# A change to a kernel

A Trainium2 kernel in raw Bass. Each change is traced through the code before it is run; then its result is given, and at the end why.

## The inputs

From the reference program:

~~~python
D_MODEL = 2048
BATCH = 1
SEQ = 256
DEPTH = 1
DEC_BATCH = 8
DEC_SEQ = 4
PAST_LEN = 256
PAGE_SIZE = 128
GDN_HEADS = 8
GDN_DK = 128
GDN_DV = 128
GDN_CONV = 4
GDN_CHUNK = 64
GDN_QK_W = GDN_HEADS * GDN_DK
GDN_V_W = GDN_HEADS * GDN_DV
DSA_HEADS = 8
DSA_KV_HEADS = 2
DSA_HEAD_DIM = 128
IDX_HEADS = 8
IDX_DIM = 64
IDX_SCALE = IDX_HEADS ** -0.5 * IDX_DIM ** -0.5
DSA_TOPK = 256
Q_BLOCK = 128
ROPE_THETA = 500000.0
ROPE_FRACTION = 4
D_FF = 5632
FFN_CONV = 3
NORM_EPS = 1e-6
kernel_name = "hybrid_gdn_dsa_convffn_decode_step"
~~~

The reference program's inputs, by name, type and shape:

~~~text
x_prompt: float32 [1, 256, 2048]
x_sample: float32 [8, 4, 2048]
c_prompt: float32 [1, 2048]
c_sample: float32 [8, 2048]
cache_k: float32 [1, 20, 128, 2, 128]
cache_v: float32 [1, 20, 128, 2, 128]
cache_idx_k: float32 [1, 20, 128, 64]
page_table: int32 [8, 2]
state_gdn: float32 [1, 8, 8, 128, 128]
state_gdn_conv: float32 [1, 8, 3, 3072]
state_ffn_conv: float32 [1, 8, 2, 11264]
w_ada: float32 [1, 2048, 12288]
b_ada: float32 [1, 12288]
g_norm1: float32 [1, 2048]
w_in: float32 [1, 2048, 10328]
w_gdn_conv: float32 [1, 4, 3072]
a_log: float32 [1, 8]
dt_bias: float32 [1, 8]
g_gdn_norm: float32 [1, 128]
w_gdn_out: float32 [1, 1024, 2048]
w_dsa_out: float32 [1, 1024, 2048]
w_o: float32 [1, 2048, 2048]
g_norm2: float32 [1, 2048]
w_up: float32 [1, 2048, 11264]
w_ffn_conv: float32 [1, 3, 11264]
b_ffn_conv: float32 [1, 11264]
w_down: float32 [1, 5632, 2048]
g_final: float32 [2048]
~~~

## The kernel

This version passes the check below. Parts that the changes do not touch are left out, as marked.

~~~python
from contextlib import ExitStack
import numpy as np
import concourse.bass as bass
from concourse import mybir
P = 128
D_MODEL, SEQ, DB, TS = 2048, 256, 8, 4
PAGE, PAST, NPOOL = 128, 256, 20
H, DK, CONV = 8, 128, 4
QH, KV, HD = 8, 2, 128
IH, ID = 8, 64
D_FF, FCONV = 5632, 3
ROPE_THETA, EPS = 500000.0, 1e-6
NS = DB * TS
N = SEQ + NS
NC = 1 + DB
NCP = NC + NC % 2
KT = D_MODEL // P
KS, CT = 4, 2
SLOT = KS * CT * P
RAW, RAW_I, RAW_M, RAW_A = 8, 6, 7, 4
RING, RING_I, RING_M, RING_A = 4, 3, 2, 2
QKV_T, Z_T, DSA_T = 3 * H, H, 16
# ... lines 23 to 25 left out
HB = 4
# ... lines 27 to 34 left out
V_BADA = 0
V_G1 = V_BADA + 6 * KT
# ... lines 37 to 42 left out
V_ALL = V_GN + 1
PHASES = [("ada1", 2 * KT // CT * (KT // KS)), ("small", KT // KS), ("dsa", DSA_T // CT * (KT // KS)), ("z", Z_T // CT * (KT // KS)),
          ("qkv", QKV_T // CT * (KT // KS)), ("ada2", 4 * KT // CT * (KT // KS)),
          ("out", (KT // CT) * (2 * (KT // KS) + 2 * (H // KS))), ("wo", KT // CT * (KT // KS)),
          ("ffn", NCH * 2 * FC // CT * (KT // KS) + (NCH - 1) * KT // CT), ("last", KT // CT)]
BASE = {}
_b = 0
for _n, _c in PHASES:
# ... lines 51 to 57 stand in the diff
LO_TILE = (12, 13, 14, 15, 10, 11, 8, 9)
# ... lines 59 to 66 stand in the diff
    n, s = divmod(j, KT // KS)
    if N_DSA <= n < N_Z:
# ... lines 69 to 78 stand in the diff
KIND = [(k, FILL[:j].count(k)) for j, k in enumerate(FILL)]
TB = 2
AK, AS = KS // TB, KT * TB // KS
D_AT = [j for j, (k, _) in enumerate(KIND) if k == "D"]
A_LAST = [j for j, (k, i) in enumerate(KIND) if k == "A" and i % AS == AS - 1]
TURN_AT = {a + 1: g for g, a in enumerate(A_LAST)}
# ... lines 85 to 91 stand in the diff
HALVES = (0, P // 2)
NPAIR, QST = H // 2, 22
NPOS = NPAIR * PST + NTAIL
QUAD_POS = [1 + i * (NPAIR * PST - 2) // (2 * QST) for i in range(2 * QST)]
def fill_gaps():
    w = {"A": 4 * CT * P, "D": 24 * N}
    total, at, gaps = sum(w[k] for k in FILL), 0, [[] for _ in range(NPOS)]
# ... lines 99 to 105 left out
def quad_at(p):
    return divmod(QUAD_POS.index(p), QST) if p in QUAD_POS else None
def mix_slot(j):
    kind, i = KIND[j]
    if kind == "A":
        return BASE["ada2"] + TB * (KT // KS) * (i // AS) + i % AS // TB
# ... lines 112 to 117 stand in the diff
_b = BASE["ffn"]
for _n, (_c, _k) in enumerate(SUPERS):
    BASE[f"up{_n}"] = _b
    _b += _k * 2 * FC // CT * (KT // KS)
    BASE[f"dn{_n}"] = _b
# ... lines 123 to 129 left out
def ffn_slots():
    per, up_of = 4 * (KT // KS) + KT // CT, (0, KT // KS, 2 * (KT // KS) + KT // CT, 3 * (KT // KS) + KT // CT)
    out = []
    for first, count in SUPERS:
# ... lines 134 to 211 left out
def decoder_step(nc, A, O):
    f32, f32r, i32 = mybir.dt.float32, mybir.dt.float32r, mybir.dt.int32
    ALU, ACT, AX = mybir.AluOpType, mybir.ActivationFunctionType, mybir.AxisListType
    ds = bass.ds
    ctx = ExitStack()
    with ctx:
        base0 = ((nc.sbuf_base + 31) // 32) * 32
        class Place:
            def __init__(self, at):
                self.at = at
            def take(self, name, shape, dt=f32):
                size = 4 * int(np.prod(shape[1:]))
                t = nc.alloc_sbuf_tensor_at(name, shape, dt, offset=self.at)
                self.at += (size + 31) // 32 * 32
                return t
# ... lines 227 to 230 left out
        for name, size in CONST_SIZE.items():
# ... lines 232 to 236 left out
        ident, ones = cv["ident"], cv["ones"]
# ... lines 238 to 245 left out
        vec = fixed.take("vec", [P, V_ALL])
        ada = fixed.take("ada", [P, 6 * KT, NC])
        c_f = fixed.take("c_f", [P, KT, NCP])
# ... lines 249 to 251 left out
        h_hi = fixed.take("h_hi", [P, KT, N], f32r)
        h_lo = fixed.take("h_lo", [P, KT, N], f32r)
# ... lines 254 to 265 left out
        raw, rest, w_hi = three(raw_a, raw_b, raw_c), three(rest_a, rest_b, rest_c), three(hi_a, hi_b, hi_c)
        rest_at = fixed.at
# ... lines 268 to 271 left out
        pd = Place(rest_at).take("pd", [P, KT, N])
# ... lines 273 to 276 left out
        cond_2 = (cond_t, cond_u)
        qkv = pl.take("qkv", [P, QKV_T, N])
# ... lines 279 to 333 left out
        tp = Place(tail_at)
# ... lines 335 to 343 left out
        amul = np_.take("amul", [P, KT, NC])
# ... lines 345 to 347 left out
        tt = gp.take("tt", [P, 8, P])
        dec = Place(gp.at).take("dec", [P, 4, P])
        x_p = gp.take("x_p", [P, 4, P])
# ... lines 351 to 367 stand in the diff
        ttc = gq.take("ttc", [P, 8, BL])
        b_c = r_1[:, 0, :].rearrange("p (c n) -> p c n", c=4)
        nv_1 = gq.take("nv_1", [P, 2, P])
        gs = Place(dead_at)
        kv_s = gs.take("kv_s", [P, 2, P])
        kq_b = gq.take("kq_b", [P, 4, DB, 2 * TS])
# ... lines 374 to 390 left out
        NT = 2 * H + 2
# ... lines 392 to 408 left out
        mix = Place(qkv_at + 2 * H * N * 4).take("mix_hi", [P, KT, N], f32r)
# ... lines 410 to 424 left out
        bank = [ctx.enter_context(nc.psum_tensor(f"bank{i}", [P, 512], f32)) for i in range(8)]
        hs_p = bank[2][:, :].rearrange("p (k n) -> p k n", k=KT)
        def sem(name):
            return ctx.enter_context(nc.semaphore(name))
        raw_in = [sem(f"raw_in{i}") for i in range(RAW)]
        raw_free = [sem(f"raw_free{i}") for i in range(RAW)]
        hi_ready = sem("hi_ready")
        lo_ready = sem("lo_ready")
        ring_free = sem("ring_free")
        cond_cp = sem("cond_cp")
        cond_done = sem("cond_done")
        grp_free = [sem(f"grp_free{i}") for i in range(4)]
        c_in = sem("c_in")
        const_in, x_in, out_done = sem("const_in"), sem("x_in"), sem("out_done")
# ... lines 439 to 441 left out
        xr_ready, sq_sum = sem("xr_ready"), sem("sq_sum")
        x_in2 = sem("x_in2")
        h_t, h_hi_ready, h_lo_ready = sem("h_t"), sem("h_hi_ready"), sem("h_lo_ready")
        hs_t, hs_hi, hs_lo = sem("hs_t"), sem("hs_hi"), sem("hs_lo")
        conv_w, conv_y, conv_used, conv_z = sem("conv_w"), sem("conv_y"), sem("conv_used"), sem("conv_z")
        small_done = sem("small_done")
        row_dve, row_act = sem("row_dve"), sem("row_act")
        G = {n: sem("gdn_" + n) for n in (
            "pe rq tr sq ssq ln rowm e dec kend nv t bt xs us s1c r1 o rs root on ot og oh ol spout").split()}
        Q = {n: sem("quad_" + n) for n in "pe kqv e dec nv t bt xs ksc r us o rs root on up og oh ol".split()}
        sin, sout = [sem("quad_sin0"), sem("quad_sin1")], [sem("quad_sout0"), sem("quad_sout1")]
# ... lines 453 to 456 left out
        ada_free, pd_done, mix_part, mix_cast = sem("ada_free"), sem("pd_done"), sem("mix_part"), sem("mix_cast")
        X = {n: sem("dsa_" + n) for n in (
            "load raw rot rotd v l8 iwt iwd sw idx rel acc iqm sidx srel ssc newk ikl kvl vt vtd clr qm "
            "s m p pn pt ptm pts o on ot end outd").split()}
        g_sig, mix_done = sem("g_sig"), sem("mix_done")
        x_done = sem("x_done")
# ... lines 463 to 469 stand in the diff
                                   ("up0", 16, 2), ("dn0", 8, 2), ("up1", 16, 2), ("dn1", 8, 2), ("up2", 12, 2), ("dn2", 8, 2)):
            gbase[name] = list(used)
            for s_ in range(sets):
                used[s_] += (groups - s_ + sets - 1) // sets
# ... lines 474 to 485 stand in the diff
            if name == "go":
                j, per_j = 2 * g + 1, 2 * per
            elif name == f"dn{len(SUPERS) - 1}":
                j, per_j = last_down(g, SUPERS[-1][1] - 1), 0
            elif name[:2] == "dn":
                k = SUPERS[int(name[2])][1]
                j, per_j = k * g + k - 1, k * per
            else:
                j, per_j = 4 * g + 3, 4 * per
# ... lines 495 to 509 stand in the diff
            return 3 if (name, j) == ("go", 1) else 1
        def raw_of(name, r):
            return raw_m[r] if name == "mix" else raw[r]
        def rest_in(name, r):
            return rest_m[r] if name == "mix" else rest[r]
        def wait_fill(eng, j):
            r, use = raw_at("mix", j)
            eng.wait_ge(raw_free[r], use + 2)
# ... lines 518 to 525 left out
        def _(sp):
            def load(r, use, slot):
                sp.wait_ge(raw_free[r], use + 1)
                sp.dma_start(raw[r].rearrange("p k c -> p (k c)"),
                             A["stream"][ds(slot, 1), :, :].rearrange("s p n -> (s p) n")).then_inc(raw_in[r], 16)
            def load_one(r, use, at, ring=raw):
                sp.wait_ge(raw_free[r], use + 1)
                sp.dma_start(ring[r].rearrange("p k c -> p (k c)"), A["stream"][at, :, :]).then_inc(raw_in[r], 16)
            def load_rows(r, use, at, k):
                sp.wait_ge(raw_free[r], use + 1)
                sp.dma_start(raw_m[r].rearrange("p (g k) c -> p g (k c)", g=TB),
                             A["stream"][ds(at, TB, step=KT // KS), :, k * AK * CT * P:(k + 1) * AK * CT * P].rearrange("s p n -> p s n")).then_inc(raw_in[r], 16)
# ... lines 538 to 540 left out
            def gather_ik(k):
                b, g, pid = page_of(k)
                u = ID * (b % 2)
                sp.dma_start(ik_c[u:u + ID, b // 2, PAGE * g:PAGE * (g + 1)],
                              A["cik"][ds(pid, 1), :, :].rearrange("s p n -> (s p) n")).then_inc(X["ikl"], 16)
            def gather_kv(k):
                b, g, pid = page_of(k)
                sp.dma_start(kt_c[:, b, :, PAGE * g:PAGE * (g + 1)],
                              A["ck"][ds(pid, 1), :, :].rearrange("s p (k n) -> (s p) k n", k=KV)).then_inc(X["kvl"], 16)
                sp.dma_start(v_c[:, b, g, :],
# ... lines 551 to 565 stand in the diff
                        if j == RAW_I - 1:
                            sp.dma_start(consts[:, CONST_1:], A["consts"][:, CONST_1:]).then_inc(const_in, 16)
                        if j == RAW_I:
                            sp.wait_ge(X["load"], 16)
                        if 0 <= j - RAW_I < 8:
                            gather_ik(2 * (j - RAW_I))
# ... lines 572 to 575 left out
                if n == 2:
                    after = {GAPS[QUAD_POS[s * QST + 6 + hq]][0]: (s, hq) for s in range(2) for hq in range(4)}
                    for j in range(NFILL):
                        if j - RAW_M in after:
                            s, hq = after[j - RAW_M]
                            sp.wait_ge(Q["pe"], q_pe(s, "kss", hq))
                            sp.dma_start(st[:, hq % 2, :, :].rearrange("p b n -> p (b n)"),
# ... lines 583 to 589 stand in the diff
                            load_rows(r, use, mix_slot(j), KIND[j][1] % TB)
                        else:
                            load_one(r, use, mix_slot(j), raw_m)
                    continue
                if n == 3:
                    for j in range(BASE["ffn"] - BASE["go"]):
                        r, use = raw_at("go", j)
                        if j == 5:
                            last = max(k for k in range(NFILL) if raw_at("mix", k)[0] == 6)
                            sp.wait_ge(raw_free[6], raw_at("mix", last)[1] + 2)
                            sp.wait_ge(G["pe"], g_pe(NPAIR - 1, "s2"))
# ... lines 601 to 608 left out
            for j, at in enumerate(ffn_slots()):
                r, use = raw_at("ffn", j)
                load_one(r, use, at)
            for part, (k0, k1) in enumerate(((0, 5), (5, 10), (10, 14), (14, KT))):
                sp.wait_ge(y_ready, k1)
                sp.dma_start(O["y"][:, k0 * N:k1 * N], x[:, k0:k1, :].rearrange("p k n -> p (k n)")).then_inc(out_done, 16)
            sp.wait_ge(out_done, 16 * (7 + 4))
            sp.wait_ge(G["spout"], 16 * NPAIR)
            for m in range(2):
                sp.wait_ge(sout[m], 16 * H // 2)
        @block.gpsimd
        def _(pool):
            for r in range(RAW):
                pool.sem_inc(raw_free[r], 1)
            pool.sem_inc(ring_free, RING)
            pool.sem_inc(sq_used, 2)
            pool.sem_inc(h_lo_ready, HB)
            def lo(name, j, i=0, per=0):
                r, _ = raw_at(name, j, i, per)
                q, cnt = split_at(name, j, i, per)
                pool.wait_ge(hi_ready, cnt + 1)
                nc.gpsimd.tensor_tensor(rest_in(name, r), raw_of(name, r), w_hi[q].bitcast(f32), ALU.subtract).then_inc(lo_ready, 1)
            def run(name, first, count, per):
# ... lines 632 to 637 stand in the diff
                PS = nc.gpsimd.tensor_scalar
                PS(out, sums, 1.0 / DK, EPS, ALU.mult, ALU.add)
                pool.drain()
                nc.gpsimd.tensor_tensor(out, out, cv["nhalf"].to_broadcast(out.shape), ALU.pow).then_inc(done, 1)
# ... lines 642 to 659 left out
        def _(act):
# ... lines 661 to 669 left out
            def hi(name, j, i=0, per=0):
                r, use = raw_at(name, j, i, per)
                q, cnt = split_at(name, j, i, per)
                act.wait_ge(raw_in[r], use * 16 + 16)
                act.wait_ge(ring_free, cnt + freed(name, j))
                if (name, j) == ("go", 3):
                    last = max(k for k in range(NFILL) if raw_at("mix", k)[0] == 5)
                    act.wait_ge(raw_free[5], raw_at("mix", last)[1] + 2)
                A_(w_hi[q], raw_of(name, r), ACT.Copy).then_inc(hi_ready, 1)
# ... lines 679 to 686 left out
            def rms(n):
                act.wait_ge(ssq_ready, n + 1)
                A_(bank[7][:, 0:N], bank[7][:, 0:N], ACT.Ln, bias=eps_c, scale=1.0 / D_MODEL)
                act.drain()
                A_(bank[7][:, 0:N], bank[7][:, 0:N], ACT.Exp, scale=-0.5).then_inc(rs_ready, 1)
            def square_quad(q):
                act.wait_ge(x_in if q < 2 else x_in2, 16)
                A_(sq1[:, 4 * q:4 * q + 4, :], x[:, 4 * q:4 * q + 4, :], ACT.Square).then_inc(sq_ready, 1)
            def round_pair(m):
                act.wait_ge(h_t, m + 1)
                act.wait_ge(xr_ready, m // 2 + 1)
                act.wait_ge(h_lo_ready, 2 * m + 2)
                for k in (2 * m, 2 * m + 1):
                    A_(h_hi[:, k, 0:SEQ], x[:, k, 0:SEQ], ACT.Identity, scale=amul[:, k, 0:1], bias=ada[:, k, 0:1])
                    last = A_(hf[:, k % HB, :], x[:, k, 0:SEQ], ACT.Identity, scale=amul[:, k, 0:1], bias=ada[:, k, 0:1])
                last.then_inc(h_hi_ready, 2)
            def round_samples(b):
                act.wait_ge(hs_t, b + 1)
                A_(h_hi[:, 4 * b:4 * b + 4, SEQ:], hs[:, 4 * b:4 * b + 4, :], ACT.Copy).then_inc(hs_hi, 1)
            def tiles_round():
                for k in range(KT):
                    if k in (0, 4):
                        act.wait_ge(hs_t, 5 + k // 4)
                        ks = slice(0, 4) if k == 0 else slice(4, KT)
                        A_(h_hi[:, ks, SEQ:], hs_p[:, ks, :], ACT.Copy).then_inc(hs_hi, 1)
                    act.wait_ge(h_t, KT // CT + k + 1)
                    A_(h_hi[:, k, 0:SEQ], bank[4 + k % 3][:, 0:SEQ], ACT.Identity,
# ... lines 714 to 733 stand in the diff
                elif j == 4 * N_IN:
                    hi("mix", 0)
            def state_load(s, hq):
# ... lines 737 to 740 left out
            def quad_tiles(s):
                for m, t in enumerate((H, 0)):
                    A_(kq_b[:, :, :, TS * m:TS * (m + 1)], qkv[:, t + 4 * s:t + 4 * s + 4, SEQ:].rearrange("p h (t b) -> p h b t", b=DB), ACT.Copy)
                for m, t in enumerate((H, 2 * H)):
# ... lines 745 to 752 stand in the diff
                A_(ln_t[:, :, :].rearrange("p m n -> p (m n)"), bank[7][:, 0:2 * NT], ACT.Ln, bias=eps_c)
                act.drain()
                A_(tb[:, T_N, :], ln_t[:, 0, :], ACT.Exp, scale=0.5)
                A_(ik_t[:, :], ln_t[:, 0, :], ACT.Exp, scale=-1.0)
                A_(tb[:, T_C, :], ln_t[:, 1, :], ACT.Exp, scale=-0.5).then_inc(G["ln"], 1)
            def raw_copy(n):
# ... lines 759 to 765 left out
                last.then_inc(X["raw"], 1)
# ... lines 767 to 837 left out
            for n in range(1, N_IN + 1):
# ... lines 839 to 895 left out
                if n == U_0:
                    act.wait_ge(conv_z, 1)
                    act.dma_start(ccx[:, :, 0:HI_S], A["gdn_hist"].rearrange("p (t n) -> p t n", t=QKV_T)).then_inc(const_in, 16)
                if N_QKV <= n - 1 < N_IN - 1:
                    silu_tiles(n - 1)
                hi_in(j + 3)
                if n == N_IN - 4:
# ... lines 903 to 908 stand in the diff
                    first_norms()
            def pair_norm(u):
                act.wait_ge(G["o"], u + 1)
# ... lines 912 to 918 left out
            def pair_round(u):
                act.wait_ge(G["og"], u + 1)
                A_(og[:, 2 * u:2 * u + 2, 0:SEQ], z[:, 2 * u:2 * u + 2, 0:SEQ], ACT.Copy).then_inc(G["oh"], 1)
# ... lines 922 to 977 left out
            def gate_tiles(j):
                what, m, _ = D_GROUPS[D_LAST[j]]
# ... lines 980 to 1012 left out
            for m in range(KT // CT):
# ... lines 1014 to 1020 left out
                if m % 4 == 3:
                    k0 = m // 4 * (KT // 2)
# ... lines 1023 to 1098 left out
        def _(dve):
            V = nc.vector
            T_, S_, STT, CP = V.tensor_tensor, V.tensor_scalar, V.scalar_tensor_tensor, V.tensor_copy
            row = lambda a: a.rearrange("p k n -> p (k n)")
            def cond_copy(n):
# ... lines 1104 to 1115 stand in the diff
                STT(amul[:, k:k + CT, :], ada[:, KT + k:KT + k + CT, :], 1.0, vec[:, V_G1 + k:V_G1 + k + CT].unsqueeze(2).to_broadcast([P, CT, NC]),
                    ALU.add, ALU.mult).then_inc(h_t, 1)
            def add_squares(q):
                t = 4 * q
                dve.wait_ge(sq_ready, q + 1)
                T_(sq1[:, t:t + 2, :], sq1[:, t:t + 2, :], sq1[:, t + 2:t + 4, :], ALU.add)
                dve.drain()
                T_(sq1[:, t, :], sq1[:, t, :], sq1[:, t + 1, :], ALU.add).then_inc(sq_sum, 1)
            def scale_x(q):
                xq = x[:, 4 * q:4 * q + 4, :]
                T_(xq, xq, bank[7][:, 0:N].unsqueeze(1).to_broadcast([P, 4, N]), ALU.mult).then_inc(xr_ready, 1)
            def lo_pair(m):
                k = 2 * m
                dve.wait_ge(h_hi_ready, k + 2)
                T_(h_lo[:, k:k + 2, 0:SEQ], hf[:, k % HB:k % HB + 2, :], h_hi[:, k:k + 2, 0:SEQ].bitcast(f32),
                   ALU.subtract).then_inc(h_lo_ready, 2)
            tb4 = lambda a: a.rearrange("p k (t b) -> p k t b", b=DB)
            of_b = lambda a: a.unsqueeze(2).to_broadcast([P, 4, TS, DB])
            def samples(b):
                k = slice(4 * b, 4 * b + 4)
                dve.drain()
                T_(tb4(hs[:, k, :]), tb4(x[:, k, SEQ:]), of_b(amul[:, k, 1:NC]), ALU.mult)
                dve.drain()
                T_(tb4(hs[:, k, :]), tb4(hs[:, k, :]), of_b(ada[:, k, 1:NC]), ALU.add).then_inc(hs_t, 1)
            def lo_samples(b):
# ... lines 1141 to 1148 stand in the diff
                if n >= 1:
                    cond_copy(n - 1)
                if n >= 3 and n % 2 == 1:
# ... lines 1152 to 1172 stand in the diff
            dve.drain()
            tb16 = lambda a: a.rearrange("p k (t b) -> p k t b", b=DB)
            of_b16 = lambda a: a.unsqueeze(2).to_broadcast([P, KT, TS, DB])
            def second_scale():
                STT(amul[:, :, :], ada[:, 4 * KT:5 * KT, :], 1.0, vec[:, V_G2:V_G2 + KT].unsqueeze(2).to_broadcast([P, KT, NC]), ALU.add, ALU.mult)
# ... lines 1178 to 1183 left out
            def second_lo_samples(ks, n):
                dve.wait_ge(hs_hi, n)
                T_(h_lo[:, ks, SEQ:], hs_p[:, ks, :], h_hi[:, ks, SEQ:].bitcast(f32), ALU.subtract).then_inc(hs_lo, 1)
            def second_lo(k):
                dve.wait_ge(h_hi_ready, KT + k + 1)
                STT(h_lo[:, k, 0:SEQ], bank[4 + k % 3][:, 0:SEQ], ada[:, 3 * KT + k, 0:1], h_hi[:, k, 0:SEQ].bitcast(f32),
                    ALU.add, ALU.subtract).then_inc(h_lo_ready, 1)
# ... lines 1191 to 1211 left out
            def cos_part(n):
                m = TURNED.index(n)
                bs, _ = grp("in", 2, n)
                tiles, kind = turned_tiles(m)
# ... lines 1216 to 1224 left out
            def sin_part(n):
                m = TURNED.index(n)
                tiles, kind = turned_tiles(m)
# ... lines 1228 to 1276 left out
            sets = [(sc_p[:, 0:P], wk_p[:, 0:P], top8[:, 0, :]), (sc_p[:, P:], wk_p[:, P:], top8[:, 1, :]),
# ... lines 1278 to 1384 left out
                dve.sem_inc(X["end"], 1)
# ... lines 1386 to 1568 left out
            def gated_sparse(j):
                what, m, _ = D_GROUPS[D_LAST[j]]
# ... lines 1571 to 1862 left out
            for n, (first, count) in enumerate(SUPERS):
# ... lines 1864 to 1866 left out
                for m in range(KT // CT):
# ... lines 1868 to 1872 left out
                    dve.sem_inc(grp_free[bs], 1)
                    dve.sem_inc(down_done, 1)
            dve.wait_ge(rs_ready, 3)
            for k in range(KT):
                STT(x[:, k, :], x[:, k, :], vec[:, V_GF + k:V_GF + k + 1], bank[7][:, 0:N], ALU.mult, ALU.mult).then_inc(y_ready, 1)
        @block.tensor
        def _(pe):
# ... lines 1880 to 1883 left out
            def wait_rest(name, j, i, per):
                _, cnt = split_at(name, j, i, per)
                pe.wait_ge(lo_ready, cnt + 1)
            def cond(n, s_):
                r, use = raw_at("ada1", 4 * n + s_)
                if s_ == 0:
# ... lines 1890 to 1896 stand in the diff
                r, use = raw_at("mix", j)
                if s_ == 0:
                    pe.wait_ge(cond_cp, 2 * KT // CT + g + 3)
                pe.wait_ge(raw_in[r], use * 16 + 16)
                for q in range(KS):
                    last = MM(bank[2][32 * q:32 * q + NCP, 0:CT * P], c_f[:, AK * s_ + q // TB, :], raw_m[r][:, AK * (q % TB) + q // TB, :],
                              start=(s_ == 0), stop=(s_ == AS - 1))
                last.then_inc(raw_free[r], 1)
            def turn(n):
                m, q = divmod(n, 2)
                bs, cnt = grp("ada1", 2, m)
# ... lines 1908 to 1914 stand in the diff
                r, _ = raw_at(name, j, i, per)
                q, cnt = split_at(name, j, i, per)
                pe.wait_ge(hi_ready, cnt + 1)
                for k in range(KS):
                    if tiles is not None:
                        pe.wait_ge(h_lo_ready, tiles + k + 1)
                    for c in range(CT):
                        w_ = w_hi[q][:, k, c * P:(c + 1) * P]
                        MM(banks[c][:, 0:N], w_, hi_of(k), start=(first and k == 0), stop=False)
                        ins = MM(banks[c][:, 0:N], w_, lo_of(k), start=False, stop=False)
                wait_rest(name, j, i, per)
                for k in range(KS):
                    for c in range(CT):
                        ins = MM(banks[c][:, 0:N], rest_in(name, r)[:, k, c * P:(c + 1) * P], hi_of(k),
                                 start=False, stop=(last_ and k == KS - 1))
                        if k == 0 and c == 0:
                            ins.then_inc(ring_free, 1)
                ins.then_inc(raw_free[r], 1)
            def group(name, sets, g, j0, nslots, hi_t, lo_t, i=0, per_g=0, per_j=0, norm=None, chunk=None, mixed=False):
                bs, cnt = grp(name, sets, g, i, per_g)
# ... lines 1935 to 1946 left out
            def norm_part(n, s_):
                pe.wait_ge(sq_ready, 4 + (n - 1) * KT + s_ + 1)
                MM(bank[7][:, 0:N], ones, sq[:, s_ % 2, :], start=False, stop=(s_ == KT - 1)).then_inc(sq_used, 1)
# ... lines 1950 to 1955 left out
                pe.sem_inc(ssq_ready, 1)
            def first_sum(q):
                pe.wait_ge(sq_sum, q + 1)
# ... lines 1959 to 1974 stand in the diff
                pe.wait_ge(X["raw"], m + 1)
                if m:
                    pe.wait_ge(X["rotd"], m)
                for _, c in tiles:
# ... lines 1979 to 1984 stand in the diff
                for hg in range(2):
                    ins = MM(bank[6][:, 2 * IH + hg:2 * IH + hg + 1], lhs8[:, hg, :],
                             ones[0:IH, 0:1], start=True, stop=True)
# ... lines 1988 to 2081 left out
            def token_rows():
                pe.wait_ge(row_act, 2)
                pe.wait_ge(G["rq"], 1)
                pe.wait_ge(X["end"], UNITS)
# ... lines 2086 to 2094 left out
            def token_sums(part):
                m, t = 1 - part // 2, H * (part // 2)
                pe.wait_ge(G["sq"], part // 2 + 1)
                if part == 0:
# ... lines 2099 to 2105 stand in the diff
                ins.then_inc(G["ssq"], 1)
            def between(n, s_):
                u = n - U_0
# ... lines 2109 to 2134 left out
                        pe.wait_ge(X["rotd"], len(TURNED))
                    unit_scores(u + 1)
            for n in range(N_IN):
                bs, cnt = grp("in", 2, n)
# ... lines 2139 to 2152 stand in the diff
                         s_ == 0, s_ == KT // KS - 1)
                    between(n, s_)
            def quad_read(s, k):
# ... lines 2156 to 2158 left out
            def fill_turn(g, done):
                pe.wait_ge(cond_cp, 2 * KT // CT + g + 4)
                pe.wait_ge(*(quad_read(*done) if done else (G["ln"], 1)))
# ... lines 2162 to 2166 left out
                last.then_inc(cond_done, 1)
            dh, dl = (lambda k: do_r[:, k, :]), (lambda k: do_r[:, LO_TILE[k], :])
            def fill(j, done):
# ... lines 2170 to 2172 left out
                else:
                    n, s_ = D_SLOTS[i]
                    what, m, size = D_GROUPS[n]
                    if i == 0:
                        bs, cnt = grp("in", 2, N_IN - 1)
# ... lines 2178 to 2195 left out
            def pair_pe(u, k):
                part = lambda t, ch: qkv[:, t + 2 * u + ch // 2, (ch % 2) * P:(ch % 2 + 1) * P]
                if k == 0:
# ... lines 2199 to 2201 left out
                    else:
                        bs, cnt = grp("in", 2, N_IN - 2)
# ... lines 2204 to 2360 left out
            done, turned = None, 0
            for p in range(NPOS):
                if pair_at(p):
                    pair_pe(*pair_at(p))
                if quad_at(p):
                    if turned:
                        pe.wait_ge(ada_free, turned)
                    done = quad_at(p)
# ... lines 2369 to 2394 left out
            for n, (first, count) in enumerate(SUPERS):
# ... lines 2396 to 2407 left out
                else:
                    for m in range(2):
                        bs, cnt = grp(dn, 2, m)
# ... lines 2411 to 2430 left out
def kernel(**inputs):
    import concourse.bacc as bacc
    from concourse.bass_utils import run_bass_kernel_spmd
    I = {k: np.asarray(v) for k, v in inputs.items()}
# ... lines 2435 to 2438 left out
    small = np.concatenate([ik_w, ik_w, pad(a_w, 32), pad(b_w, 32), pad(iw_w, 64)], 1)
# ... lines 2440 to 2513 left out
~~~

## The check

Each version is built for the chip and then run in the instruction-level simulator with its race detector on. The run must end, and the outputs must be finite and agree with the reference within bounds. A version can fail by a data race, a semaphore race, a deadlock, NaN or inf, wrong values, a read of memory that it has not written, or a refusal by the build. The simulator fills memory that was never written with NaN and refuses most reads of bytes that still belong to an earlier tile.

## Change 1, to the kernel above

~~~diff
--- before.py
+++ after.py
@@ -51,7 +51,6 @@
     BASE[_n] = _b
     _b += _c
 NSLOTS = _b
-BASE["in"] = BASE["small"]
 N_DSA, N_Z, N_QKV, N_IN = 1, 1 + DSA_T // CT, (DSA_T + Z_T) // CT, 1 + (DSA_T + Z_T + QKV_T) // CT
 D_ORDER = (6, 7, 4, 5, 0, 1, 2, 3)
 TURNED = (0, 1, 2, 3, 5, 6, 7, 8)
@@ -59,8 +58,24 @@
 U_0 = 10
 UNITS = KV + QH
 ADA_GROUP = [n // 2 + (n % 2) * (KT // CT) for n in range(2 * KT // CT)]
-SQUARE_AT, RMS_AT, XR_AT, PAIR_AT = 3, 7, 8, 9
-SAMPLE_AT = {9: 0, 10: 1, 13: 2}
+N_EARLY = 3
+EARLY = [(e % N_EARLY, e // N_EARLY) for e in range(N_EARLY * (KT // KS))]
+EARLY_AT = {(7, 0): (0,), (8, 0): (1,), (9, 0): (2,), (10, 3): (3,), (11, 3): (4,), (12, 3): (5,), (15, 0): (6,), (15, 4): (7, 8)}
+E_IN = N_EARLY * (KT // KS - 1)
+LEAD = 3
+def first_loads():
+    run = []
+    for n in range(2 * KT // CT):
+        for s_ in range(KT // KS + 1):
+            run += [("early", e) for e in EARLY_AT.get((n, s_), ())]
+            if s_ < KT // KS:
+                run.append(("ada1", 4 * n + s_))
+    for e in range(E_IN):
+        p = run.index(("early", e))
+        run.insert(max(0, p - LEAD), run.pop(p))
+    return run
+FIRST = first_loads()
+FIRST_AT = {what: p for p, what in enumerate(FIRST)}
 def ada_slot(j):
     return 4 * ADA_GROUP[j // 4] + j % 4
 def in_slot(j):
@@ -69,10 +84,11 @@
         return BASE["dsa"] + D_ORDER[n - N_DSA] * (KT // KS) + s
     if n == N_IN - 1:
         return BASE["qkv"] - KT // KS + s
-    return BASE["in"] + j + (KT // KS if n >= N_QKV else 0)
-NA, ND = 4 * KT // CT * (KT // KS), (KT // CT) * (2 * (KT // KS) + H // KS)
-FILL = "DAADAADAADAAD" * (ND // 5)
-D_GROUPS = [g for m in range(KT // CT) for g in (("gd", m, KT // KS), ("ds", m, H // KS))] + [("gg", m, KT // KS) for m in range(KT // CT)]
+    return BASE["small"] + j + (KT // KS if n >= N_QKV else 0)
+NA, ND = 4 * KT // CT * (KT // KS), (KT // CT) * (2 * (KT // KS) + H // KS) - len(EARLY)
+FILL = ("DAADAADAADAA" * 3 + "DAADAADAADAAD") * (ND // 17)
+D_GROUPS = [g for m in range(KT // CT) for g in (("gd", m, KT // KS), ("ds", m, H // KS)) if m >= N_EARLY or g[0] == "ds"] \
+    + [("gg", m, KT // KS) for m in range(KT // CT)]
 D_SLOTS = [(n, s) for n, (_, _, k) in enumerate(D_GROUPS) for s in range(k)]
 NFILL = NA + ND
 assert FILL.count("A") == NA and FILL.count("D") == ND == len(D_SLOTS)
@@ -85,7 +101,8 @@
 TURN_COL = 4 * P - CT * TB * NCP
 D_LAST = {j: D_SLOTS[i][0] for j, (k, i) in enumerate(KIND) if k == "D" and D_SLOTS[i][1] == D_GROUPS[D_SLOTS[i][0]][2] - 1}
 assert all(KIND[j][0] == "D" for j in TURN_AT)
-BASE["mix"] = BASE["ada2"]
+BASE["in"] = len(FIRST)
+BASE["mix"] = BASE["in"] + len(EARLY) - E_IN + 4 * N_IN
 BASE["go"] = BASE["mix"] + NFILL
 assert BASE["go"] + 2 * (KT // CT) == BASE["wo"]
 PST, NTAIL = 21, 5
@@ -112,6 +129,9 @@
     n, s = D_SLOTS[i]
     what, m, _ = D_GROUPS[n]
     return BASE["out"] + 12 * m + {"gg": 0, "gd": 4, "ds": 10}[what] + s
+def early_slot(e):
+    m, s = EARLY[e]
+    return BASE["out"] + 12 * m + 4 + s
 def go_slot(j):
     return BASE["out"] + 12 * (j // 2) + 8 + j % 2
 SUPERS = ((0, 4), (4, 4), (8, 3))
@@ -351,17 +371,22 @@
         x_c = x_p[:, 0, :].rearrange("p (c n) -> p c n", c=4)
         kend = gp.take("kend", [P, 4, P])
         assert gp.at <= rest_at
-        sq_ = Place(rest_at)
-        sqp = sq_.take("sqp", [P, 2 * H, SEQ])
+        sq_ = Place(rest_at + 4 * CT * N_EARLY * N)
+        sqp_k = sq_.take("sqp_k", [P, H, SEQ])
         sqs = sq_.take("sqs", [P, 2 * H, NS])
         assert sq_.at <= qkv_at
         gq = Place(tail_at)
         st = gq.take("st", [P, 2, DB, P])
         rows_q = Place(gq.at).take("rows_q", [H, 4, H, NS])
         kmask = gq.take("kmask", [P, DB, P])
+        sqp_2 = (sqp_k, Place(gq.at).take("sqp_q", [P, H, SEQ]))
         qkd = gq.take("qkd", [P, 4, P])
         o_t = gq.take("o_t", [P, 4, P])
         u_t = gq.take("u_t", [P, 2, P])
+        assert gq.at >= tp.at
+        park_a = Place(gq.at).take("park_a", [P, CT * N_EARLY - 1, N])
+        park = [park_a[:, t, :] for t in range(CT * N_EARLY - 1)] + [qkv[:, QKV_T - 4, :]]
+        assert gq.at + 4 * (CT * N_EARLY - 1) * N <= nc.sbuf_usable_end
         st_p = gq.take("st_p", [P, 2, P])
         st_fin = gq.take("st_fin", [P, 2, P])
         r_1 = gq.take("r_1", [P, 2, P])
@@ -463,7 +488,8 @@
         tap_done, tap_used, y_done, sil_done = sem("tap_done"), sem("tap_used"), sem("y_done"), sem("sil_done")
         act_done, act_hi_done, act_ready, down_done = sem("act_done"), sem("act_hi_done"), sem("act_ready"), sem("down_done")
         hist_in, hist_z = sem("hist_in"), sem("hist_z")
-        y_ready = sem("y_ready")
+        y_ready, parked = sem("y_ready"), sem("parked")
+        E_BANK, TURN_W = (0, 2, 6), 64
         used = [0] * 4
         gbase = {}
         for name, groups, sets in (("ada1", KT // CT, 2), ("in", N_IN, 2), ("go", KT // CT, 4), ("wo", KT // CT, 3),
@@ -474,12 +500,13 @@
         def grp(name, sets, g, i=0, per=0):
             return g % sets, gbase[name][g % sets] + g // sets + i * (per // sets)
         stretches, uses = [], [0] * RAW
-        for first, end, size in ((0, BASE["in"], RAW), (BASE["in"], BASE["ada2"], RAW_I), (BASE["mix"], BASE["go"], RAW_M), (BASE["go"], NSLOTS, RAW)):
+        for first, end, size in ((0, BASE["in"], RAW), (BASE["in"], BASE["mix"], RAW_I), (BASE["mix"], BASE["go"], RAW_M), (BASE["go"], NSLOTS, RAW)):
             stretches.append((first, end, size, list(uses)))
             for s_ in range(end - first):
                 uses[s_ % size] += 1
         def raw_at(name, j, i=0, per=0):
-            s_ = BASE[name] + j
+            s_ = BASE[name] + j if name not in ("ada1", "early", "in") else BASE["in"] + len(EARLY) - E_IN + j if name == "in" \
+                else FIRST_AT[name, j] if (name, j) in FIRST_AT else BASE["in"] + j - E_IN
             first, _, size, before = next(t for t in stretches if t[0] <= s_ < t[1])
             return (s_ - first) % size, before[(s_ - first) % size] + (s_ - first) // size + i * (per // size)
         def wait_group(eng, name, g, i=0, per=0):
@@ -495,15 +522,17 @@
             r, use = raw_at(name, j, i, per_j)
             eng.wait_ge(raw_free[r], use + 2)
         def split_at(name, j, i=0, per=0):
+            if name == "early":
+                return j % RING_I, j
             if name == "in":
-                return j % RING_I, j
+                return (len(EARLY) + j) % RING_I, len(EARLY) + j
             if name == "mix":
-                return (KIND[j][1] + 1) % RING_M, 4 * N_IN + KIND[j][1]
+                return (KIND[j][1] + 1) % RING_M, len(EARLY) + 4 * N_IN + KIND[j][1]
             s_ = BASE[name] + j
-            return (s_ + RING - 1) % RING, s_ - BASE["in"] - NA + i * per
-        assert BASE["go"] % RING == 0 and 4 * N_IN % RING_I == 1 and ND % RING_M == 0
+            return (s_ + RING - 1) % RING, s_ - BASE["go"] + len(EARLY) + 4 * N_IN + ND + i * per
+        assert BASE["go"] % RING == 0 and (len(EARLY) + 4 * N_IN) % RING_I == 1 and ND % RING_M == 0
         def freed(name, j):
-            if name == "in":
+            if name in ("early", "in"):
                 return 1 + RING - RING_I
             if name == "mix":
                 return 1 + RING - RING_M if KIND[j][1] else RING - RING_M
@@ -551,15 +580,18 @@
                               A["cv"][ds(pid, 1), :, :].rearrange("s p n -> (s p) n")).then_inc(X["kvl"], 16)
             for n, (first, end, size, before) in enumerate(stretches):
                 if n == 0:
-                    for j in range(BASE["in"]):
-                        r, use = raw_at("ada1", j)
-                        load_one(r, use, ada_slot(j))
-                        if j in (9, 13):
-                            k0, done = (0, x_in) if j == 9 else (KT // 2, x_in2)
+                    for what in FIRST:
+                        r, use = raw_at(*what)
+                        load_one(r, use, ada_slot(what[1]) if what[0] == "ada1" else early_slot(what[1]))
+                        if what in (("ada1", 2), ("ada1", 4)):
+                            k0, done = (0, x_in) if what[1] == 2 else (KT // 2, x_in2)
                             sp.dma_start(x[:, k0:k0 + KT // 2, :].rearrange("p k n -> p (k n)"),
                                          A["x"][:, k0 * N:(k0 + KT // 2) * N]).then_inc(done, 16)
                     continue
                 if n == 1:
+                    for e in range(E_IN, len(EARLY)):
+                        r, use = raw_at("early", e)
+                        load_one(r, use, early_slot(e))
                     for j in range(4 * N_IN):
                         r, use = raw_at("in", j)
                         load_one(r, use, in_slot(j))
@@ -583,7 +615,7 @@
                                          A["state"][4 * s + (hq + 2) % 4, :, :]).then_inc(sin[hq % 2], 16)
                         r, use = raw_at("mix", j)
                         if j == 5:
-                            sp.wait_ge(ring_free, RING + 4 * N_IN - 1)
+                            sp.wait_ge(ring_free, RING + len(EARLY) + 4 * N_IN - 1)
                         if j == 6:
                             sp.wait_ge(raw_free[5], raw_at("mix", 5)[1] + 1)
                         if KIND[j][0] == "A":
@@ -632,6 +664,8 @@
                 with pool.Fori(0, count // per) as i:
                     for j in range(per):
                         lo(name, first + j, i, per)
+            for e in range(len(EARLY)):
+                lo("early", e)
             for j in range(4 * N_IN):
                 lo("in", j)
             def root_of_mean(out, sums, done):
@@ -714,20 +748,48 @@
                        bias=ada[:, 3 * KT + k, 0:1]).then_inc(h_hi_ready, 1)
             def early_ln():
                 A_(rsq_s[:, :], eps_c, ACT.Ln, bias=eps_c)
-            for n in range(2 * KT // CT):
-                if SQUARE_AT <= n < SQUARE_AT + 4:
-                    square_quad(n - SQUARE_AT)
-                if n == RMS_AT:
-                    act.wait_ge(const_in, 48)
-                    rms(0)
-                if PAIR_AT <= n:
-                    round_pair(n - PAIR_AT)
-                if n - 1 in SAMPLE_AT:
-                    round_samples(SAMPLE_AT[n - 1])
-            for j in range(RING_I):
-                hi("in", j)
-            round_pair(KT // CT - 1)
+            def keep_early(g):
+                r, use = raw_at("early", len(EARLY) - N_EARLY + g)
+                act.wait_ge(raw_free[r], use + 2)
+                for c in range(CT):
+                    last = A_(park[CT * g + c], bank[E_BANK[g] + c][:, 0:N], ACT.Copy)
+                last.then_inc(parked, 1)
+            def early_gates():
+                act.wait_ge(X["o"], UNITS)
+                for g in range(N_EARLY):
+                    for c in range(CT):
+                        last = A_(pd[:, CT * g + c, :], park[CT * g + c], ACT.Sigmoid)
+                    last.then_inc(g_sig, 1)
+            for q in range(4):
+                square_quad(q)
+            act.wait_ge(const_in, 48)
+            rms(0)
+            round_pair(0)
+            round_pair(1)
+            round_samples(0)
+            hi("early", 0)
+            round_pair(2)
+            hi("early", 1)
+            hi("early", 2)
+            round_pair(3)
+            round_samples(1)
+            hi("early", 3)
+            round_pair(4)
+            hi("early", 4)
+            hi("early", 5)
+            round_pair(5)
+            round_samples(2)
+            hi("early", 6)
+            round_pair(6)
+            for e in (7, 8, 9):
+                hi("early", e)
+            round_pair(7)
             round_samples(3)
+            hi("early", 10)
+            hi("early", 11)
+            for g in range(N_EARLY):
+                hi("in", g)
+                keep_early(g)
             def hi_in(j):
                 if j < 4 * N_IN:
                     hi("in", j)
@@ -745,8 +807,8 @@
                     last = A_(kv_s[:, m, :].rearrange("p (h n) -> p h n", h=4), qkv[:, t + 4 * s:t + 4 * s + 4, SEQ:], ACT.Copy)
                 last.then_inc(Q["kqv"], 1)
             def first_squares(m):
-                for t in (8 * m, 8 * m + 4):
-                    A_(sqp[:, t:t + 4, :], qkv[:, t:t + 4, 0:SEQ], ACT.Square)
+                for t in (0, 4):
+                    A_(sqp_2[m][:, t:t + 4, :], qkv[:, 8 * m + t:8 * m + t + 4, 0:SEQ], ACT.Square)
                 A_(sqs[:, 8 * m:8 * m + 8, :], qkv[:, 8 * m:8 * m + 8, SEQ:], ACT.Square).then_inc(G["sq"], 1)
             def first_norms():
                 act.wait_ge(G["ssq"], 4)
@@ -903,6 +965,8 @@
                     act.wait_ge(G["rq"], 1)
                     state_load(0, 0)
                     state_load(0, 1)
+                if n == N_IN - 4:
+                    early_gates()
                 if n in (N_IN - 4, N_IN - 3):
                     first_squares(n - N_IN + 4)
                 if n == N_IN - 1:
@@ -1104,12 +1168,12 @@
                 wait_group(dve, "ada1", n)
                 if n >= 2:
                     dve.wait_ge(cond_done, n - 1)
-                CP(cond_2[n % 2][:, :], bank[2 * (n % 2)][:, 0:CT * P]).then_inc(cond_cp, 1)
+                CP(cond_2[n % 2][:, :], bank[4][:, CT * P * (n % 2):CT * P * (n % 2 + 1)]).then_inc(cond_cp, 1)
             def cond_bias(m):
                 k = CT * m
                 halves = lambda a: a[:, 0:2 * KT, :].rearrange("p (q k) n -> p q k n", q=2)[:, :, k:k + CT, :]
                 dve.wait_ge(cond_done, 2 * m + 2)
-                T_(halves(ada), bank[2 * (m % 2) + 1][:, 0:CT * 2 * NCP].rearrange("p (c q n) -> p q c n", c=CT, q=2)[:, :, :, 0:NC],
+                T_(halves(ada), bank[5][:, TURN_W * (m % 2):TURN_W * (m % 2) + CT * 2 * NCP].rearrange("p (c q n) -> p q c n", c=CT, q=2)[:, :, :, 0:NC],
                    vec[:, V_BADA:V_BADA + 2 * KT].rearrange("p (q k) -> p q k", q=2)[:, :, k:k + CT].unsqueeze(3).to_broadcast([P, 2, CT, NC]),
                    ALU.add).then_inc(grp_free[m % 2], 1)
                 dve.drain()
@@ -1141,8 +1205,7 @@
                 k = slice(4 * b, 4 * b + 4)
                 dve.wait_ge(hs_hi, b + 1)
                 T_(h_lo[:, k, SEQ:], hs[:, k, :], h_hi[:, k, SEQ:].bitcast(f32), ALU.subtract).then_inc(hs_lo, 1)
-            for n in range(2):
-                V.memset(bank[2 * n][:, 0:CT * P], 0.0)
+            V.memset(bank[4][:, :], 0.0)
             dve.drain()
             dve.sem_inc(cond_cp, 2)
             for n in range(2 * KT // CT):
@@ -1152,21 +1215,25 @@
                     if n == 3:
                         dve.wait_ge(const_in, 48)
                     cond_bias((n - 3) // 2)
-                if n > PAIR_AT:
-                    lo_pair(n - PAIR_AT - 1)
-                if n - 2 in SAMPLE_AT:
-                    lo_samples(SAMPLE_AT[n - 2])
-                if SQUARE_AT <= n < SQUARE_AT + 4:
-                    add_squares(n - SQUARE_AT)
-                if XR_AT <= n < XR_AT + 4:
-                    if n == XR_AT:
+                if n in (2, 3):
+                    add_squares(2 * n - 4)
+                    add_squares(2 * n - 3)
+                if n in (4, 5):
+                    if n == 4:
                         dve.wait_ge(rs_ready, 1)
-                    scale_x(n - XR_AT)
-                if n in SAMPLE_AT:
-                    samples(SAMPLE_AT[n])
+                    scale_x(2 * n - 8)
+                    scale_x(2 * n - 7)
+                if n % 4 == 1 and n >= 5:
+                    samples((n - 5) // 4)
+                if n == 5:
+                    lo_pair(0)
+                if n % 2 == 0 and n >= 6:
+                    lo_pair((n - 4) // 2)
+                    if n % 4 == 2:
+                        lo_samples((n - 6) // 4)
             cond_copy(2 * KT // CT - 1)
+            cond_bias(KT // CT - 1)
             lo_pair(KT // CT - 2)
-            cond_bias(KT // CT - 1)
             samples(3)
             lo_pair(KT // CT - 1)
             lo_samples(3)
@@ -1890,7 +1957,7 @@
                     pe.wait_ge(cond_cp, n + 1)
                 pe.wait_ge(raw_in[r], use * 16 + 16)
                 for k in range(KS):
-                    last = MM(bank[2 * (n % 2)][32 * k:32 * k + NCP, 0:CT * P], c_f[:, s_ * KS + k, :], raw[r][:, k, :],
+                    last = MM(bank[4][32 * k:32 * k + NCP, CT * P * (n % 2):CT * P * (n % 2 + 1)], c_f[:, s_ * KS + k, :], raw[r][:, k, :],
                               start=(s_ == 0), stop=(s_ == KT // KS - 1))
                 last.then_inc(raw_free[r], 1)
             def cond_rows(j, g, s_):
@@ -1908,7 +1975,7 @@
                 pe.wait_ge(cond_cp, n + 3)
                 pe.wait_ge(grp_free[bs], cnt + 1)
                 for c in range(CT):
-                    last = MM(bank[2 * bs + 1][:, (2 * c + q) * NCP:(2 * c + q + 1) * NCP], cond_2[n % 2][:, c * P:(c + 1) * P],
+                    last = MM(bank[5][:, TURN_W * bs + (2 * c + q) * NCP:TURN_W * bs + (2 * c + q + 1) * NCP], cond_2[n % 2][:, c * P:(c + 1) * P],
                               cv["fold1"], start=True, stop=True)
                 last.then_inc(cond_done, 1)
             def slot(name, j, hi_of, lo_of, banks, first, last_, i=0, per=0, tiles=None):
@@ -1959,16 +2026,31 @@
                 last = MM(bank[7][:, 0:N], ones, sq1[:, 4 * q, :], start=(q == 0), stop=(q == 3))
                 if q == 3:
                     last.then_inc(ssq_ready, 1)
+            def early(e):
+                g, s_ = EARLY[e]
+                if (g, s_) == (2, 0):
+                    pe.wait_ge(xr_ready, 4)
+                pe.wait_ge(hs_lo, s_ + 1)
+                pe.wait_ge(h_hi_ready, (s_ + 1) * KS)
+                slot("early", e, lambda k: h_hi[:, s_ * KS + k, :], lambda k: h_lo[:, s_ * KS + k, :], (bank[E_BANK[g]], bank[E_BANK[g] + 1]),
+                     s_ == 0, s_ == KT // KS - 1, tiles=HB + s_ * KS)
             pe.wait_ge(c_ready, 1)
             for n in range(2 * KT // CT):
                 for s_ in range(KT // KS):
+                    for e in EARLY_AT.get((n, s_), ()):
+                        early(e)
                     cond(n, s_)
                     if s_ == 0 and n >= 1:
                         if n == 1:
                             pe.wait_ge(const_in, 48)
                         turn(n - 1)
-                    if s_ == 3 and SQUARE_AT <= n < SQUARE_AT + 4:
-                        first_sum(n - SQUARE_AT)
+                    if s_ == 3 and n in (2, 3):
+                        first_sum(2 * n - 4)
+                        first_sum(2 * n - 3)
+            early(E_IN - 2)
+            turn(2 * KT // CT - 1)
+            for e in range(E_IN - 1, len(EARLY)):
+                early(e)
             def rotate(n):
                 m = TURNED.index(n)
                 tiles, kind = turned_tiles(m)
@@ -1979,6 +2061,7 @@
                     ins = MM(bank[4 + c][:, 0:N], rotm[:, kind, :], rt[:, c, :], start=True, stop=True)
                 ins.then_inc(X["rot"], 1)
             def weights_t():
+                pe.wait_ge(parked, N_EARLY)
                 pe.wait_ge(X["l8"], 1)
                 for c in range(2):
                     tr(bank[6][:, c * IH:(c + 1) * IH], sm_iw[:, c * P:(c + 1) * P], IH)
@@ -2099,7 +2182,7 @@
                     pe.wait_ge(X["end"], UNITS)
                 c = part % 2
                 for h in range(H):
-                    MM(bank[7][:, m * NT + c * H + h:m * NT + c * H + h + 1], sqp[:, t + h, c * P:(c + 1) * P], ones[:, 0:1],
+                    MM(bank[7][:, m * NT + c * H + h:m * NT + c * H + h + 1], sqp_2[part // 2][:, h, c * P:(c + 1) * P], ones[:, 0:1],
                        start=True, stop=True)
                 ins = MM(bank[7][:, m * NT + 2 * H + c:m * NT + 2 * H + c + 1],
                          sqs[:, t + 4 * c:t + 4 * c + 4, :].rearrange("p h n -> p (h n)"), ones[:, 0:1], start=True, stop=True)
@@ -2139,14 +2222,8 @@
                 banks = (bank[2 * bs], bank[2 * bs + 1])
                 pe.wait_ge(grp_free[bs], cnt + 1)
                 for s_ in range(KT // KS):
-                    if n == 0:
-                        pe.wait_ge(hs_lo, s_ + 1)
-                        pe.wait_ge(h_lo_ready, HB + (s_ + 1) * KS)
-                        pe.wait_ge(h_hi_ready, (s_ + 1) * KS)
-                    if (n, s_) == (0, 0):
-                        pe.wait_ge(cond_cp, 2 * KT // CT + 1)
-                    if (n, s_) == (0, 1):
-                        turn(2 * KT // CT - 1)
+                    if s_ == 0 and n < 2:
+                        pe.wait_ge(parked, n + 1)
                     if (n, s_) == (1, 0):
                         pe.wait_ge(const_in, 64)
                     slot("in", 4 * n + s_, lambda k: h_hi[:, s_ * KS + k, :], lambda k: h_lo[:, s_ * KS + k, :], banks,
~~~

### Trace

1. Hunks in order.
- Constants: `EARLY` (12 slots, e → (e%3, e//3)), `EARLY_AT`, `E_IN`=9, `FIRST`; `ND`=68, new `FILL`, `D_GROUPS`; `BASE["in"]`, `BASE["mix"]`; `early_slot`.
- SBUF: `sqp` split into `sqp_k`, `sqp_q`; `park_a` plus `qkv[:, 20, :]`.
- `parked`, `E_BANK`=(0,2,6), `TURN_W`; `raw_at`, `split_at`, `freed` (`raw_in`, `raw_free`, `ring_free`, `hi_ready`).
- SP: load order, earlier x loads, the `ring_free` wait. Pool: `lo("early")`.
- ACT: new opening sequence, `keep_early`, `early_gates` (`pd`, `g_sig`), `first_squares`.
- DVE: `cond_copy` on bank 4, `cond_bias` on bank 5, memset of bank 4, new schedule.
- PE: `cond` to bank 4, `turn` to bank 5, `early`, `weights_t`, `token_sums`, "in" loop waits replaced by `parked`.

2. Counts. KT=16, N_IN=1+48/2=25, NA=128, ND=8·10−12=68. One `FILL` period: 3×(4 D, 8 A) + (5 D, 8 A) = 17 D, 32 A; ×4 gives 68 and 128, so the assert holds. `D_GROUPS`: 5·4+8·2+8·4=68. `FIRST` has 64 ada1 entries plus early 0..8 = 73. `BASE["mix"]`=73+3+100=176, `BASE["go"]`=372. `BASE["wo"]`=64+4+32+16+48+128+96=388=372+16. 372%4=0, 112%3=1, 68%2=0. All printed asserts close.

3. PE order against `EARLY_AT`. The loop issues early 0..5 at (7,0),(8,0),(9,0),(10,3),(11,3),(12,3) and 6 at (15,0). Key (15,4) is never reached by `s_` in 0..3; `early(E_IN - 2)`=7, `turn(15)`, then 8..11 follow the loop. Each e is issued once.

4. Bank 4 in the old code: group n wrote `bank[2*(n%2)]`, so groups n and n+1 sat in banks 0 and 2. Now both halves are in one bank: `bank[4][32*k:32*k+NCP, 256*(n%2):256*(n%2+1)]`, k=0..3, which touches all four quadrants. `cond_copy(n)` reads `bank[4][:, 256*(n%2):...]` over all 128 partitions. Question: is the DVE read of group n ordered against the PE writes of group n+1?

5. The PE side. `cond(n, 0)` waits `cond_cp >= n + 1`; `cond_cp` starts at 2 through `dve.sem_inc(cond_cp, 2)` and `cond_copy(m)` raises it to m+3.
- n=0 needs 1, n=1 needs 2: both met by the initial increment.
- n=2 needs 3, which is copy 0 done. n=8 needs 9, copy 6. n=15 needs 16, copy 13.
So `cond(n+1, 0)` waits only for copy n−1, never copy n.

6. The DVE side. `cond_copy(0)` (DVE trip n=1) waits `wait_group(dve, "ada1", 0)`; the printed part sets `j = 4*g+3` and waits `raw_free[r] >= use+2`, the last matmul of `cond(0, 3)`. For n≥2 it also waits `cond_done >= n-1`, that is `turn(n-2)`, which PE issues after `cond(n-1, 0)`. Neither wait involves group n+1. After `cond(0,3)` completes, DVE may read bank 4 columns 0:256 while PE issues `cond(1,0)` into columns 256:512, gated only by `raw_in`. The first wait on copy 0 is `pe.wait_ge(cond_cp, n + 3)` in `turn(0)`, and it comes after `cond(1, 0)` in the code (`if s_ == 0 and n >= 1`). The four matmuls of `cond(1,0)` and `cond_copy(0)` therefore have no semaphore path between them in either direction.

7. Does the column split close it? The Trainium skill, "PSUM — Partial Sum Buffer", states that two engines on one bank × quadrant at once raise a collision error even on disjoint columns, and that guards must go by bank × quadrant, not by address. Quadrants 0..3 of bank 4 are written by PE and read by DVE. The pair is unordered on every trip: copy 0 against `cond(1,0)`, copy 7 against `cond(8,0)`, copy 14 against `cond(15,0)`. This is a PSUM bank conflict, in the first phase of the kernel.

8. Accumulation bits in bank 4. `start=(s_ == 0)` of group n+1 clears the bits of the whole bank × quadrant, but group n has issued its last matmul by then, and matmuls complete in program order per the same page. Data stay, so values are right. The memset covers all 512 columns before the `cond_cp` increment, after `dve.drain()`; partitions outside the 10 per quadrant read zeros.

9. Bank 5. `turn(n)` with m=n//2 writes columns 64·(m%2)+0..40; `cond_bias(m)` waits `cond_done >= 2m+2` (turn(2m+1)) and reads that range. `turn(2m+2)` writes the other range, waiting `grp_free[bs]` for m−1 and `cond_cp >= 2m+5`, copy 2m+2. `cond_bias(0)` runs at DVE trip 3, where `cond_copy(2)` is issued just before it. `turn(2)` waits for copy 2 only, so it can write bank 5 while `cond_bias(0)` reads it. Formerly these were banks 1 and 3. A second unordered same-bank pair, later than step 6.

10. Banks 6 and 7 for group 2. `early(2)` writes bank 7 after `xr_ready >= 4`, so all `scale_x` reads are complete; those followed `rs_ready`, after `rms(0)`. `start=True` at k=0 overwrites. Closed. `keep_early(g)` waits for the last matmul of e=9+g; "in" groups 0 and 1 wait `parked >= 1, 2` before reusing banks 0..3, and `weights_t` waits 3 before bank 6.

11. Removed waits in the "in" loop (`hs_lo`, `h_lo_ready`, `h_hi_ready`). `early(9)` waits `hs_lo >= 4`, `h_hi_ready >= 16`, `h_lo_ready` up to 4+12+4=20 on PE earlier in program order, so they are covered. The removed `cond_cp >= 17` guarded bank 0, which cond no longer uses; `turn(15)` waits 18.

12. Deadlock, first trips. `early(0)` at (7,0) needs `hs_lo>=1` (DVE trip 6, `lo_samples(0)`), `h_lo_ready>=8` (`lo_pair(1)`, trip 6). Trip 6 needs copy 5, group 5 done, and `cond_done>=4`, all before (7,0). `early(3)` at (10,3) needs `lo_samples(1)`, `lo_pair(3)` at trip 10: copy 9 and `turn(7)` are earlier. `early(6)` needs trip 14. `early(9)` needs `cond_bias(7)`, after `turn(15)`, which needs copy 15, independent of `early(7)`. ACT: `hi("early", 9)` waits `ring_free >= 11`, given by `early(6)` (4+7), before `round_pair(7)`. No cycle found.

13. `park` placement against `st_p`, `qkv` tile 20 and `pd` against `sqp_k` depends on lines left out, as do the `g_sig` counts in `gate_tiles`; not decidable here. `sqp_k` starts 6·288·4=6912 bytes past `rest_at`, clear of `pd` tiles 0..5.

14. Weighing. Counts and asserts close, no cycle appears, values in banks 4 and 5 are right by address. The unordered bank-4 pair of steps 5 to 7 exists on every schedule and is met at group 1 of the first phase, ahead of the bank-5 pair and of anything in the `park` region. The residual doubt is a space assert at build or a detector that goes by address. The forecast is a data race as a PSUM bank conflict on bank 4.

Verdict before the run: it fails with a data race (chance of passing: 22 in 100).

### Result

The version failed with a data race.

~~~text
PsumBankConflict: PSUM bank conflict (core 0): PE WRITE(bank4) and the earlier DVE READ(bank4) both use PSUM bank 4, partitions 0-31, and nothing orders them: the earlier instruction is DVE instruction #2 and engine PE is only synchronized with DVE instructions through #1.
Prior Instruction I-5498 : DVE TensorCopy wait:S[raw_free3]>=2 out=[dt.float32@cond_t_55_set:[[256, 128], [1, 256]]] in=[dt.float32@bank4_set:[[512, 128], [1, 256]]]  update:S[cond_cp]++1
Current Instruction I-8963 :  PE Matmult wait:S[raw_in4]>=16 out=[dt.float32@bank4_set+256:[[512, 10], [1, 256]]] in=[dt.float32@raw_b_63_set:[[2048, 128], [1, 256]], dt.float32@c_f_52_set:[[160, 128], [1, 10]]] start_tensor_calc=True stop_tensor_calc=False tile_size=(128, 32) tile_position=(0, 0) 
~~~

## Trying a fix

Steps 5 to 7 found it: DVE instruction #2 is `cond_copy(0)` reading `cond_t` from bank 4 columns 0:256, and the `bank4_set+256` write is `cond(1, 0)`. Step 9's bank 5 pair is the same slip: `turn(2m+2)` needs `cond_bias(m)` finished. Both need waits.

~~~diff
--- before.py
+++ after.py
@@ -1955,5 +1955,5 @@
                 r, use = raw_at("ada1", 4 * n + s_)
                 if s_ == 0:
-                    pe.wait_ge(cond_cp, n + 1)
+                    pe.wait_ge(cond_cp, n + 2)
                 pe.wait_ge(raw_in[r], use * 16 + 16)
                 for k in range(KS):
@@ -1974,4 +1974,6 @@
                 bs, cnt = grp("ada1", 2, m)
                 pe.wait_ge(cond_cp, n + 3)
+                if m:
+                    pe.wait_ge(h_t, m)
                 pe.wait_ge(grp_free[bs], cnt + 1)
                 for c in range(CT):
~~~

`cond_cp` at n + 2 is copy n−1, so group n enters bank 4 after that read; n = 0 is met by the initial 2. `h_t` at m is the end of `cond_bias(m-1)`, whose bank 5 read comes before it on DVE. `turn(n-1)` already needed copy n−1, and `cond_bias(m-1)` needs only turns up to 2m−1, so no cycle appears. The main risk is a fault in the `park`, `sqp_q`, `pd` or `g_sig` code that rests on left-out lines. Chance of passing: 70 in 100.

The patched version passed the check.

The pass confirms that, with both waits, no race is reported and no cycle is left; it was not run on a chip. By the code, the `cond_cp` wait closes the reported pair and the `h_t` wait closes the one of step 9. In the message `cond_copy(0)` reads bank 4 and writes `cond_t`; `cond_t` itself is not in bank 4. The patch cures the fault and keeps the early slots. It gives up the overlap of copy n with group n+1. The `h_t` wait also covers the `amul` write, more than bank 5 needs; by the code, `cond_bias` ahead of `cond_copy` on DVE would serve there, but that order was not run. No run tested the `h_t` hunk alone.

## Why change 1 failed

The deciding rule is in the Trainium skill, "PSUM — Partial Sum Buffer": two engines on one bank × quadrant collide even on disjoint columns. The same waits stand in the passing kernel, protected there by `bank[2 * (n % 2)]` for the rows and `bank[2 * bs + 1]` for the turns: separate banks. A chip would be harmed when the two overlap: status 1004 and wrong read values, per that page (not run).

The trace in hindsight. Steps 5 to 7 decided it, and their counts recount correctly. Step 9 holds as well: its bank 5 pair, `turn(2)` against `cond_bias(0)`, was not reported, because the run ended at the first error, and the patched version orders it through `h_t`. The lines of `wait_group` that step 6 uses are all printed, between the kernel and the diff, and `raw_free3>=2` in the message agrees with them. Step 13 stood on left-out lines: the first run shows that the space asserts held, and the patched version passes with `park`, `sqp_2` and `pd` unchanged.

To carry over. When a change packs two alternating PSUM buffers into column halves of one bank, recount the waits by bank × quadrant: the writer of half n+1 must be ordered with the other engine's read of half n, which a wait designed for reuse at n+2 does not give.
